# A change to a kernel

A Trainium2 kernel in raw Bass. Each change is traced through the code before it is run; then its result is given, and at the end why.

## The inputs

From the reference program:

~~~python
D_MODEL = 1024
BATCH = 1
SEQ = 512
DEPTH = 2
DEC_BATCH = 8
DEC_SEQ = 4
PAST_LEN = 4096
PAGE_SIZE = 128
D_FF = 2816
ML_HEADS = 4
ML_DK = 128
ML_DV = D_MODEL // ML_HEADS
GLA_HEADS = 4
GLA_DK = 128
GLA_DV = D_MODEL // GLA_HEADS
GLA_RANK = 16
GLA_TAU = 16.0
LRU_WIDTH = D_MODEL
LRU_BLOCKS = 8
LRU_BW = LRU_WIDTH // LRU_BLOCKS
LRU_C = 8.0
CONV_W = 4
CHUNK = 64
N_BRANCH = 3
EPS = 1e-6
ML_QK = ML_HEADS * ML_DK
GLA_QK = GLA_HEADS * GLA_DK
SPLITS = (ML_QK, ML_QK, D_MODEL, D_MODEL, 2 * ML_HEADS, GLA_QK, GLA_QK, D_MODEL, D_MODEL, GLA_RANK, LRU_WIDTH, LRU_WIDTH, N_BRANCH * D_MODEL)
D_IN = ML_QK * 2 + D_MODEL * 2 + 2 * ML_HEADS + GLA_QK * 2 + D_MODEL * 2 + GLA_RANK + LRU_WIDTH * 2 + N_BRANCH * D_MODEL
kernel_name = 'hybrid_mlstm_gla_rglru_macaron_step'
F32 = jnp.float32
~~~

The reference program's inputs, by name, type and shape:

~~~text
x_prompt: float32 [1, 512, 1024]
x_sample: float32 [8, 4, 1024]
state_mlstm_C: float32 [2, 8, 4, 256, 128]
state_mlstm_n: float32 [2, 8, 4, 128]
state_mlstm_m: float32 [2, 8, 4]
state_gla_S: float32 [2, 8, 4, 128, 256]
state_lru_h: float32 [2, 8, 1024]
state_lru_conv: float32 [2, 8, 3, 1024]
norm_ffn1: float32 [2, 1024]
w_ffn1_in: float32 [2, 1024, 5632]
w_ffn1_out: float32 [2, 2816, 1024]
norm_mix: float32 [2, 1024]
w_in: float32 [2, 1024, 11288]
b_ml_if: float32 [2, 8]
g_ml_norm: float32 [2, 1024]
w_gla_lr2: float32 [2, 16, 512]
b_gla_gate: float32 [2, 512]
g_gla_norm: float32 [2, 1024]
w_conv: float32 [2, 4, 1024]
b_conv: float32 [2, 1024]
w_lru_a: float32 [2, 8, 128, 128]
b_lru_a: float32 [2, 1024]
w_lru_i: float32 [2, 8, 128, 128]
b_lru_i: float32 [2, 1024]
lru_lambda: float32 [2, 1024]
w_out: float32 [2, 1024, 1024]
norm_ffn2: float32 [2, 1024]
w_ffn2_in: float32 [2, 1024, 5632]
w_ffn2_out: float32 [2, 2816, 1024]
norm_final: float32 [1024]
~~~

## The kernel

This version passes the check below. Parts that the changes do not touch are left out, as marked.

~~~python
from contextlib import ExitStack
import concourse.bass as bass
from concourse import mybir
F32 = mybir.dt.float32
F32R = mybir.dt.float32r
I32 = mybir.dt.int32
ALU = mybir.AluOpType
ACT = mybir.ActivationFunctionType
ds = bass.ds
P = 128
D = 1024
KT = D // P
DEPTH = 2
T = 512
SEQS, TS = 8, 4
NS = SEQS * TS
N = T + NS
HALF = N // 2
FF = 2816
HEADS = 4
DK = 128
DV = D // HEADS
C = 128
NC = T // C
EPS = 1e-6
NEG = -1e30
LEVELS = [64, 32, 16, 8, 4, 2, 1]
NL = len(LEVELS)
SM = DV + P
NLS = 2
FF_HALVES = [12, 10]
assert sum(FF_HALVES) * P == FF
W_SLOT = 2048
FFN_BLOCKS = sum(FF_HALVES) + 2 * KT
FFN_TILES = 2 * sum(FF_HALVES) + 2 * KT
HEAD_BLOCKS, HEAD_TILES = 4, 8
LRU_BLOCKS, LRU_TILES = 3, 6
MIX_BLOCKS = 2 * HEADS * HEAD_BLOCKS + KT // 2 * LRU_BLOCKS
GATE_TILES = 2
MIX_TILES = GATE_TILES + 2 * HEADS * HEAD_TILES + KT // 2 * LRU_TILES
OUT_BLOCKS, OUT_TILES = KT // 2, KT
BLK_MIX = FFN_BLOCKS
BLK_OUT = BLK_MIX + MIX_BLOCKS
BLK_FFN2 = BLK_OUT + OUT_BLOCKS
LAYER_BLOCKS = BLK_FFN2 + FFN_BLOCKS
TILE_MIX = FFN_TILES
TILE_OUT = TILE_MIX + MIX_TILES
TILE_FFN2 = TILE_OUT + OUT_TILES
LAYER_TILES = TILE_FFN2 + FFN_TILES
V_MIX, V_FFN2, V_NEXT, V_GML, V_GGLA = 0, 8, 16, 24, 32
V_CONV, V_BCONV, V_BA, V_BI, V_LAM, V_BGLA = 40, 72, 80, 88, 96, 104
V_COLS = 108
V_FIRST = DEPTH * V_COLS
V_ALL = V_FIRST + KT
GATE_W = KT * P
STORES = 2 + HEADS * 3 + HEADS * 2 + 4
def spread(ap, dim, n):
    shape = list(ap.shape)
    shape[dim] = n
    return ap.broadcast_to(shape)
class Chain:
    def __init__(self, eng, sem, ready):
        self.eng, self.sem, self.ready, self.n = eng, sem, ready, 0
        self.spare = eng.alloc_register(f"{sem.name}_spare")
        eng.reg_mov(self.spare, 1)
    def hold(self):
        self.eng.reg_alu(self.spare, self.spare, 1, ALU.max)
    def end(self):
        self.eng.wait_ge(self.ready, self.spare)
    def restart(self):
        self.hold()
        self.eng.sem_clear(self.sem)
        self.n = 0
    def link(self, ins):
        self.n += 1
        ins.then_inc(self.sem, 1)
        self.eng.wait_ge(self.sem, self.n)
CONST_LOADS = 21
def trunk(nc, x_T, w_up1, w_down1, w_mix, w_gates, w_o, w_up2, w_down2, vec, b_if, w_lr2, w_ra, w_ri, consts, level_masks,
          m0, c0, n0, s0, h0, conv0, o_y, o_pc, o_pm, o_ps, o_ph, o_pconv,
          o_sc, o_sn, o_sm, o_ss, o_sh, o_sconv, rows_dram):
    with ExitStack() as ctx:
        def sb(name, shape, dt=F32, where=ctx):
            return where.enter_context(nc.sbuf_tensor(name, shape, dt))
        def sem(name):
            return ctx.enter_context(nc.semaphore(name))
        x = sb("x", [P, KT, N])
        xh = sb("xh", [P, KT, N], F32R)
        xl = sb("xl", [P, KT, N], F32R)
        stage = sb("stage", [P, 2, W_SLOT])
        wh = sb("wh", [P, 2, W_SLOT], F32R)
        wl = sb("wl", [P, 2, W_SLOT], F32R)
        V = sb("vectors", [P, V_ALL])
        ones = sb("ones", [P, P])
        ident = sb("ident", [P, P])
        eps_t = sb("eps_t", [P, 1])
        one_t = sb("one_t", [P, 1])
        zero_t = sb("zero_t", [P, 1])
        acc = sb("acc", [P, N])
        sq = sb("sq", [P, N])
        xg = sb("xg", [P, N])
        sd = sb("sd", [P, N])
        rstd = sb("rstd", [P, N])
        sdT = sb("sdT", [P, 5])
        rstdT = sb("rstdT", [P, 5])
        c8 = sb("c8", [P, DEPTH * KT])
        nc8 = sb("nc8", [P, DEPTH * KT])
        masks = sb("masks", [P, NL, P], I32)
        neg_p = sb("neg_p", [P, P])
        neg_s = sb("neg_s", [NS, NS])
        seqm = sb("seqm", [P, SEQS])
        seq0 = sb("seq0", [P, SEQS])
        wSs = sb("wSs", [P, NS])
        pick = sb("pick", [P, 2, NS])
        reset = sb("reset", [P, N])
        bif = sb("bif", [HEADS, DEPTH, 2])
        m0t = sb("m0t", [HEADS, DEPTH, SEQS])
        t8 = sb("t8", [P, SEQS])
        m_out = sb("m_out", [HEADS, 1 + SEQS])
        ff = ExitStack()
        hh = sb("hh", [P, FF_HALVES[0], N], F32R, ff)
        hl = sb("hl", [P, FF_HALVES[0], N], F32R, ff)
        gwh, gwl = (t[:, FF_HALVES[1]:FF_HALVES[0], :].rearrange("p t n -> p (t n)")[:, 0:GATE_W] for t in (hh, hl))
# ... lines 124 to 130 left out
        heads = ExitStack()
        qT = sb("qT", [P, N], where=heads)
        kT = sb("kT", [P, N], where=heads)
        qs = sb("qs", [P, N], where=heads)
        val = sb("val", [P, NC + 1, DV + P], where=heads)
        seven = sb("seven", [P, NL, N], where=heads)
        wS = sb("wS", [P, N], where=heads)
        Kw = sb("Kw", [P, NC, P], where=heads)
        Kf = sb("Kf", [P, P], where=heads)
        w1 = sb("w1", [P, 1], where=heads)
        K4 = sb("K4", [P, P], F32R, heads)
# ... lines 142 to 144 left out
        CS = sb("CS", [P, SEQS, DV], where=heads)
# ... lines 146 to 173 left out
        def psum(name, shape):
            return ctx.enter_context(nc.psum_tensor(name, shape, F32))
        pair = [psum("stream_a", [P, 2, 512]), psum("stream_b", [P, 2, 512])]
        Q = psum("mix", [P, 4, 512])
        const_loaded = sem("const_loaded")
        x_loaded = [sem("x_loaded_0"), sem("x_loaded_1")]
        vec_loaded = sem("vec_loaded")
# ... lines 181 to 205 left out
        dve_chain, act_chain = sem("dve_chain"), sem("act_chain")
# ... lines 207 to 220 left out
        b_fac, b_ring, b_took = sem("b_factors"), sem("b_ring_full"), sem("b_ring_took")
# ... lines 222 to 232 left out
        glr = xg[64:80, :]
        kh, bc, eb = sq, acc, sd
        rr, aa = sd, (sq, xg)
        first_sq = (sq, xg)
        def halves(ap):
            return ap.rearrange("p (a b) -> p a b", a=2)
        def banks(p):
            return p[:, :, 0:HALF]
        block = ctx.enter_context(nc.Block())
        @block.sync
        def _(sp):
            sp.dma_start(V[:], vec).then_inc(vec_loaded, 16)
            sp.dma_start(x[:, KT // 2:KT, :], x_T[:, KT // 2:KT, :]).then_inc(x_loaded[1], 16)
            def load(n, slot, src):
                sp.wait_ge(split_done, n + 1)
                width = src.shape[1]
                sp.dma_start(stage[:, slot, 0:width], src).then_inc(block_loaded[slot], 16)
            def ffn(L, first, w_up, w_down, gates=False):
                n = L * LAYER_BLOCKS + first
# ... lines 252 to 281 left out
        def _(pool):
            pool.memset(eps_t[:], EPS)
            pool.memset(zero_t[:], 0.0)
            pool.memset(wSs[:], 0.0)
            pool.memset(seq0[:], 0.0)
            pool.memset(pick[:], 0.0)
            pool.memset(one_t[:], 1.0).then_inc(split_done, 2)
            pool.memset(rstdT[:], 1.0).then_inc(tile_done, 2)
            pool.memset(sdT[:], 1.0).then_inc(init_done, 1)
            pool.wait_ge(x_loaded[1], 16)
            col = 0
            for dst, rows, copies in ((ident, P, 1), (ones, P, 1), (neg_p, P, 1), (neg_s, NS, 1),
                                      (seqm, NS, P // NS), (reset, P, 1)):
                width = dst.shape[1]
                for g in range(copies):
                    pool.dma_start(dst[g * rows:(g + 1) * rows, :],
                                   consts[0:rows, col:col + width]).then_inc(const_loaded, 16)
                if dst is seqm:
                    pool.wait_ge(init_done, 1)
                    pool.dma_start(seq0[0:NS, :], consts[0:NS, col:col + width]).then_inc(const_loaded, 16)
                col += width
            for s_ in range(SEQS):
                g, h, tok = s_ % 4, s_ // 4, s_ * TS
                pool.dma_start(pick[g * NS:(g + 1) * NS, h, tok:tok + TS],
                               consts[0:NS, tok:tok + TS]).then_inc(const_loaded, 16)
            pool.dma_start(masks[:], level_masks).then_inc(const_loaded, 16)
            pool.dma_start(bif[:], b_if).then_inc(const_loaded, 16)
            pool.dma_start(m0t[:], m0).then_inc(const_loaded, 16)
        @block.tensor
        def _(pe):
            def three_pass(out, lhs, rhs, first, last):
                (lh, ll), (rh, rl) = lhs, rhs
                for a, b, f, z in ((lh, rh, first, False), (ll, rh, False, False), (lh, rl, False, last)):
                    mm = [pe.matmul(out(h), a(h), b(h), start=f, stop=z) for h in range(2)]
                return mm[-1]
            def block_ready(n):
                pe.wait_ge(split_done, n + 3)
            def tile(t, slot, k_tiles, width, col, act=(xh, xl), weights=(wh, wl), late=None, fresh=None,
                     count=1, ks=None):
                p = pair[slot]
                ks = ks or range(k_tiles)
# ... lines 323 to 336 left out
            def norm_squares():
                pe.wait_ge(const_loaded, 16 * CONST_LOADS)
                for h in range(2):
                    mm = pe.matmul(Q[:, h, 0:HALF], ones[:], acc[:, h * HALF:(h + 1) * HALF], start=True, stop=True)
                return mm
            def ffn_in_block(L, n, t, j, norm=None):
                block_ready(n)
                tile(t, 0, KT, 2 * P, 0, weights=(wh[:, j], wl[:, j]), fresh=norm)
                if norm is not None:
                    pe.wait_ge(acc_ready, norm)
                    norm_squares().then_inc(norm_sum, 1)
                tile(t + 1, 1, KT, 2 * P, P, weights=(wh[:, j], wl[:, j]))
            def ffn(L, first, first_tile, h_base, norm):
                n = L * LAYER_BLOCKS + first
                t = L * LAYER_TILES + first_tile
                hd = L * (2 * sum(FF_HALVES)) + h_base
                for half, tiles in enumerate(FF_HALVES):
                    start = 0
                    if half == 0:
                        for j in range(2):
                            ffn_in_block(L, n + j, t + 2 * j, j, norm if j == 0 else None)
                        start = 1
                    with pe.Fori(start, tiles // 2) as i:
# ... lines 360 to 368 left out
            def value_tiles(t, j):
                for which, starts in enumerate(([c * C for c in range(NC)], [N - C])):
                    pe.wait_ge(tile_free, t + which + 1)
                    for c, tok in enumerate(starts):
                        out = pair[which][:, c // 2, c % 2 * DV:(c % 2 + 1) * DV]
                        for k in range(KT):
                            for a, b, f, z in ((xh, wh, k == 0, False), (xl, wh, False, False),
                                               (xh, wl, False, k == KT - 1)):
                                mm = pe.matmul(out, a[:, k, tok:tok + C], b[:, j, k * DV:(k + 1) * DV],
                                               start=f, stop=z)
                    mm.then_inc(tile_done, 1)
            def pair_block(n, t, j, after_first=None, inside=((), ())):
                block_ready(n)
                for e in range(2):
                    done = 0
                    for k, between in inside[e]:
                        tile(t + e, e, KT, 2 * P, e * P, weights=(wh[:, j], wl[:, j]), ks=range(done, k))
                        between()
                        done = k
                    tile(t + e, e, KT, 2 * P, e * P, weights=(wh[:, j], wl[:, j]), ks=range(done, KT))
                    if after_first and e == 0:
                        after_first()
            def gate_block(L):
                pe.wait_ge(gate_split, L + 1)
                tile(L * LAYER_TILES + (TILE_MIX + 1), 1, KT, P, 0, weights=(gwh, gwl), count=GATE_TILES,
                     fresh=L * (3 * KT) + 2 * KT)
                pe.wait_ge(acc_ready, L * (3 * KT) + 2 * KT)
                norm_squares()
                for c in range(NC + 1):
                    tok = c * C if c < NC else N - C
                    mm = pe.matmul(Q[:, 2, c:c + 1], acc[:, tok:tok + C], ones[:, 0:1], start=True, stop=True)
                mm.then_inc(norm_sum, 1)
            def state_reads(b_, done):
                for s_ in range(SEQS):
                    g, h = s_ % 4, s_ // 4
                    mm = pe.matmul(Q[g * NS:(g + 1) * NS, b_, h * DV:(h + 1) * DV], qs[:, T:N], CS[:, s_, :],
                                   start=True, stop=True)
                mm.then_inc(done, 1)
            def sample_states(b_, v, out_col):
                for h in range(2):
                    c0_ = h * DV + v * P
                    mm = pe.matmul(Q[:, b_, out_col:out_col + NS], hsq[:, 0, c0_:c0_ + P], pick[:, h, :],
                                   start=False, stop=h == 1, skip_group_check=True)
                return mm
            def sample_updates(pair_, b_, done):
                for e in range(2):
                    mm = pe.matmul(Q[:, b_, e * DV:(e + 1) * DV], Kws[:, 2 * pair_ + e, :], V4[:],
                                   start=True, stop=True)
                mm.then_inc(done, 1)
            def column_sum(src, b_, done):
                for h in range(2):
                    mm = pe.matmul(Q[:, b_ + h, 0:HALF], ones[:], src[:, h * HALF:(h + 1) * HALF], start=True, stop=True)
                mm.then_inc(done, 1)
            def mlstm_head(L, i, first=False):
                B = L * HEADS + i
# ... lines 424 to 439 left out
                pe.transpose(Q[0:NS, 2, NS:NS + P], kT[:, sm], ident[:])
                mm = pe.matmul(Q[0:NS, 2, 0:NS], kT[:, sm], qT[:, sm], start=True, stop=True)
                if first:
                    pe.wait_ge(a_row, L + 1)
                    for c in range(NC + 1):
                        row = merged[0:HEADS, 3, :]
                        m = C if c < NC else NS
                        mm = pe.matmul(Q[0:m, 2, 200 + c * HEADS:200 + (c + 1) * HEADS], row[:, c * C:c * C + m],
                                       ident[0:HEADS, 0:HEADS], start=True, stop=True)
                mm.then_inc(a_scores, 1)
                def updates():
                    pe.wait_ge(a_kw, B + 1)
                    for c in range(NC):
                        pe.matmul(Q[:, c, 0:DV + P], Kw[:, c, :], val[:, c, :], start=True, stop=True).then_inc(a_u, 1)
                def sample_out(v):
                    pe.matmul(Q[:, 3, SM + v * NS:SM + (v + 1) * NS], val[:, NC, v * P:(v + 1) * P],
                              wSs[:], start=True, stop=False, skip_group_check=True)
                    if v < 2:
                        sample_states(3, v, SM + v * NS)
                def reads():
                    pe.wait_ge(a_cs, B * 32 + 32)
                    pe.wait_ge(a_c, B * NC + NC)
                    state_reads(3, a_rd)
                pair_block(n + 2, t + 4, 0, updates, ((), ((KT - 2, reads),)))
                def over_chunks(v):
                    vs = slice(v * P, (v + 1) * P)
                    for c in range(NC):
                        sl = slice(c * C, (c + 1) * C)
                        mm = pe.matmul(Q[:, v, sl], val[:, c, vs], wS[:, sl], start=True, stop=c == 0)
                        if c:
                            mm = pe.matmul(Q[:, v, sl], Cst[:, c - 1, vs], qs[:, sl], start=False, stop=True)
                    return mm
                over_chunks(2)
                pe.wait_ge(a_rows_read, B + 1)
# ... lines 474 to 476 left out
                pe.matmul(Q[:, 3, SM + 2 * NS:SM + 3 * NS], ones[:], qn[:], start=False, stop=True,
                          skip_group_check=True)
                pe.matmul(Q[:, 3, SM + 3 * NS:SM + 3 * NS + SEQS], Kf[:], seq0[:],
                          start=True, stop=True).then_inc(a_den, 1)
                over_chunks(0)
                over_chunks(1).then_inc(a_out, 1)
                def mean():
                    pe.wait_ge(a_h, B + 1)
                    column_sum(wS, 0, a_mean)
                    pe.wait_ge(a_keys, B + 1)
                    sample_updates(0, 2, a_us)
                    sample_updates(1, 3, a_us)
                def third():
                    pe.wait_ge(head_samples, taken + 1)
                    sample_updates(2, 2, a_us)
# ... lines 492 to 496 left out
            def decays(B, b_):
                pe.wait_ge(b_lr, B * 16 + 16)
                for h in range(2):
                    mm = pe.matmul(Q[:, b_ + h, 0:HALF], lr2[64:80, :], xg[64:80, h * HALF:(h + 1) * HALF],
                                   start=True, stop=True)
                mm.then_inc(b_z, 1)
            def gla_head(L, i, first=False, last=False):
                B = L * HEADS + i
                n = L * LAYER_BLOCKS + i * HEAD_BLOCKS + (BLK_MIX + HEADS * HEAD_BLOCKS)
                t = L * LAYER_TILES + i * HEAD_TILES + (TILE_MIX + GATE_TILES + HEADS * HEAD_TILES)
                if first:
                    pe.wait_ge(root_done, L * (2 * HEADS) + HEADS + 1 + i)
                    decays(B, 0)
                pair_block(n, t, 0)
                block_ready(n + 1)
                value_tiles(t + 2, 1)
                sm = slice(T, N)
                def ring(r):
                    if r >= 4:
                        pe.wait_ge(b_took, B * 10 + (r - 3))
                    return r % 4
                def scores():
                    pe.wait_ge(b_fac, B + 1)
                    pe.wait_ge(root_done, L * (2 * HEADS) + HEADS + 1 + i)
                    for r in range(NL + 1):
                        q = ring(r)
                        for c in range(NC):
                            sl = slice(c * C, (c + 1) * C)
                            lhs, rhs = (kT[:, sl], qT[:, sl]) if r == 0 else (seven[:, r - 1, sl], seven[:, r - 1, sl])
                            mm = pe.matmul(Q[:, q, sl], lhs, rhs, start=True, stop=True)
                        mm.then_inc(b_ring, 1)
                    q = ring(NL + 1)
                    for c in range(NC):
                        sl = slice(c * C, (c + 1) * C)
                        mm = pe.transpose(Q[:, q, sl], kh[:, sl], ident[:])
                    mm.then_inc(b_ring, 1)
                    q = ring(NL + 2)
                    pe.transpose(Q[0:NS, q, P:2 * P], kh[:, sm], ident[:])
                    pe.matmul(Q[0:NS, q, 0:NS], kT[:, sm], qT[:, sm], start=True, stop=True)
                    for e in range(NLS):
                        lv = seven[:, NL - NLS + e, sm]
                        mm = pe.matmul(Q[0:NS, q, (e + 1) * NS:(e + 2) * NS], lv, lv, start=True, stop=True)
                    mm.then_inc(b_ring, 1)
                pair_block(n + 2, t + 4, 0, scores)
                pe.wait_ge(b_took, B * 10 + 10)
                for c in range(NC):
                    pe.matmul(Q[:, c, 0:DV], Kw[:, c, :], val[:, c, 0:DV], start=True, stop=True).then_inc(b_u, 1)
                def chunk_outputs(v):
                    vs = slice(v * P, (v + 1) * P)
                    for c in range(NC):
                        sl = slice(c * C, (c + 1) * C)
                        mm = pe.matmul(Q[:, v, sl], val[:, c, vs], wS[:, sl], start=True, stop=c == 0)
                        if c:
                            mm = pe.matmul(Q[:, v, sl], Cst[:, c - 1, vs], qs[:, sl], start=False, stop=True)
                    return mm
                def outputs():
                    pe.wait_ge(b_c, B * NC + NC)
                    if not last:
                        decays(B + 1, 2)
                    chunk_outputs(0)
# ... lines 557 to 578 left out
            def lru_pair(L, i, j2):
# ... lines 580 to 582 left out
                def gates(j):
                    if j2 == 0 and j == 0:
                        pe.wait_ge(l_w, L * 64 + i * 32 + 32)
                    pe.wait_ge(l_xc, pr * 2 + (j + 1))
                    pe.wait_ge(l_sig, pr * 2 + (j + 1))
                    for w_, b_ in ((wra, 0), (wri, 2)):
                        for h in range(2):
                            mm = pe.matmul(Q[:, b_ + h, 0:HALF], w_[:, 2 * j2 + j, :], xc[:, j, h * HALF:(h + 1) * HALF],
                                           start=True, stop=True)
                    mm.then_inc(l_ri, 1)
                s0_ = j2 % 2
                pair_block(n, t, s0_)
                pair_block(n + 1, t + 2, 1 - s0_, lambda: gates(0))
                gates(1)
                pair_block(n + 2, t + 4, s0_)
            with pe.Fori(0, DEPTH) as L:
                ffn(L, 0, 0, 0, L * (3 * KT) + KT)
# ... lines 600 to 623 left out
        def _(act):
            chain = Chain(act, act_chain, init_done)
            act.dma_start(x[:, 0:KT // 2, :], x_T[:, 0:KT // 2, :]).then_inc(x_loaded[0], 16)
            act.wait_ge(init_done, 1)
            def ln_1p_exp_neg_abs(dst, src, done):
                chain.link(act.activation(dst, src, ACT.Abs))
                chain.link(act.activation(dst, dst, ACT.Exp, scale=-1.0))
                act.activation(dst, dst, ACT.Ln, bias=one_t[0:dst.shape[0], :]).then_inc(done, 1)
            def split_hi(nh, slot, through, width):
                act.wait_ge(block_loaded[slot], nh * 16 + 16)
                act.wait_ge(tile_done, through + 3)
                act.activation(wh[:, slot, 0:width], stage[:, slot, 0:width], ACT.Copy).then_inc(hi_done, 1)
            def high_part(m, g_col):
                act.activation(xh[:, m, :], x[:, m, :], ACT.Copy, scale=V[:, ds(g_col, 1)]).then_inc(xh_ready, 1)
# ... lines 638 to 648 left out
            def decay_rates():
                for l in range(DEPTH):
                    ln_1p_exp_neg_abs(c8[:, l * KT:(l + 1) * KT],
                                      V[:, l * V_COLS + V_LAM:l * V_COLS + V_LAM + KT], c8_in)
            def norm_root(k, tokens_too=False):
                act.wait_ge(norm_sum, k + 1)
                if tokens_too:
                    act.activation(sdT[:], Q[:, 2, 0:NC + 1], ACT.Sqrt, bias=eps_t[:], scale=1.0 / D)
                act.activation(halves(sd[:]), banks(Q[:, 0:2]), ACT.Sqrt, bias=eps_t[:],
                               scale=1.0 / D).then_inc(sd_ready, 1)
            def tile_taken(t):
                act.wait_ge(tile_free, t + 3)
            def squares(t, m, g_col):
                tile_taken(t)
                high_part(m, g_col)
                act.activation(sq[:], x[:, m, :], ACT.Square).then_inc(sq_ready, 1)
# ... lines 665 to 669 left out
                    def up(i, width):
                        for j in range(2):
                            tj = i * 4 + (t + 2 * j)
                            tile_taken(tj)
                            act.activation(sg[:], gs[:], ACT.Silu).then_inc(silu_done, 1)
                            split_hi(i + (nh + 1), j, tj + 1, width)
# ... lines 676 to 685 left out
                    def down(i, width):
                        for j in range(2):
                            if half == 1:
                                squares(i * 2 + (t + j), i * 2 + j, g_col + i * 2 + j)
                            if width:
                                split_hi(i + (nh + 1), j, i * 2 + (t + j), width)
# ... lines 692 to 695 left out
            def gate_tiles(t):
                for v in range(2):
                    if v:
                        yield
                    tile_taken(t + v)
                    act.activation(Gm[:, v, :], tg[:], ACT.Sigmoid).then_inc(gate_act, 1)
                for v in range(2):
                    yield
                    tile_taken(t + 2 + v)
                    act.activation(tg[:], tg[:], ACT.Sigmoid).then_inc(gate_act, 1)
            def head_root():
                act.activation(halves(hsq[:, 1, :]), banks(Q[:, 0:2]), ACT.Sqrt, bias=eps_t[:],
                               scale=1.0 / DV).then_inc(root_done, 1)
            def load_rows(i):
                act.dma_start(RB[:, 0:3, :].rearrange("p a b -> p (a b)"),
                              spread(rows_dram[ds(i, 1), 0:3 * N], 0, P)).then_inc(a_rows, 16)
            def mlstm_head(L, i, first=False, last=False):
                B = L * HEADS + i
# ... lines 714 to 754 left out
            def log_decays(L, i):
                B = L * HEADS + i
                act.wait_ge(b_zin, B + 1)
                if i + 1 < HEADS:
                    act.dma_start(lr2[64:80, :], w_lr2[L, i + 1]).then_inc(b_lr, 16)
                chain.restart()
                ln_1p_exp_neg_abs(seven[:, 1, :], seven[:, 0, :], b_ln)
            def gla_head(L, i):
                B = L * HEADS + i
# ... lines 764 to 775 left out
                act.activation(eb[:], bc[:], ACT.Exp, scale=inv)
                act.activation(kh[:], kh[:], ACT.Exp, scale=inv).then_inc(b_exp, 1)
                split_hi(nh + 1, 1, t + 3, 2 * D)
                gates = gate_tiles(t + 4)
# ... lines 780 to 816 left out
                def gelu(v):
                    tile_taken(t + 2 + v)
                    act.activation(lyg[:, v, :], lyg[:, v, :], ACT.Gelu_apprx_tanh).then_inc(l_act, 1)
                def split(b):
                    split_hi(nh + (3 * j2 + b) // 2, (3 * j2 + b) % 2, t + 2 * b - 3, 2 * D)
# ... lines 822 to 831 left out
            def mix(L):
# ... lines 833 to 859 left out
                for dst, src in ((o_ph[L], ph), (o_sh[L], sh), (o_pconv[L], pcv), (o_sconv[L], scv)):
                    act.dma_start(dst, src[:]).then_inc(state_stored, 16)
                with act.Fori(0, OUT_BLOCKS // 2) as i:
                    for j in range(2):
# ... lines 864 to 874 left out
        def _(dve):
# ... lines 876 to 879 left out
            def tile_ready(t):
                dve.wait_ge(tile_done, t + 3)
            def take(t, slot, dst, scale=None):
                tile_ready(t)
                if scale is None:
                    ins = tt_(halves(dst), banks(pair[slot]), rs2, ALU.mult)
                else:
                    ins = stt(halves(dst), banks(pair[slot]), scale, rs2, ALU.mult, ALU.mult)
                ins.then_inc(tile_free, 1)
                dve.wait_ge(tile_free, t + 3)
            def split_lo(n, slot, width):
                dve.wait_ge(hi_done, n + 1)
                tt_(wl[:, slot, 0:width], stage[:, slot, 0:width], wh[:, slot, 0:width].bitcast(F32),
                    ALU.subtract).then_inc(split_done, 1)
            def prepare(m, g_col, n_sq, squares=sq):
                dve.wait_ge(xh_ready, n_sq + 1)
                stt(xl[:, m, :], x[:, m, :], V[:, ds(g_col, 1)], xh[:, m, :].bitcast(F32), ALU.mult, ALU.subtract)
                dve.wait_ge(sq_ready, n_sq + 1)
                tt_(acc[:], acc[:], squares[:], ALU.add).then_inc(acc_ready, 1)
                dve.wait_ge(acc_ready, n_sq + 1)
            def residual(t, slot, m, scale):
                tile_ready(t)
                stt(halves(x[:, m, :]), banks(pair[slot]), scale, halves(x[:, m, :]),
                    ALU.mult, ALU.add).then_inc(tile_free, 1)
                dve.wait_ge(tile_free, t + 3)
            def clear_acc():
                chain.restart()
                link(dve.memset(acc[:], 0.0))
            def reciprocal_norm(k):
                dve.wait_ge(sd_ready, k + 1)
                chain.restart()
                link(dve.reciprocal(rstd[:], sd[:]))
# ... lines 912 to 941 left out
                    def down(i, width):
                        chain.restart()
                        for j in range(2):
                            residual(i * 2 + (t + j), j, i * 2 + j, 0.5)
                            if half == 1:
                                prepare(i * 2 + j, g_col + i * 2 + j, norm * KT + i * 2 + (KT + j))
                            if width:
                                split_lo(i * 2 + (n + 2 + j), j, width)
# ... lines 950 to 969 left out
            def decay_rates():
                dve.wait_ge(c8_in, DEPTH)
                for l in range(DEPTH):
                    s_ = slice(l * KT, (l + 1) * KT)
                    lam = V[:, l * V_COLS + V_LAM:l * V_COLS + V_LAM + KT]
                    link(ts_(t8[:, 0:KT], lam, -1.0, 0.0, ALU.mult, ALU.max))
                    link(tt_(t8[:, 0:KT], t8[:, 0:KT], c8[:, s_], ALU.add))
                    link(ts_(c8[:, s_], t8[:, 0:KT], -8.0, None, ALU.mult))
                    link(ts_(nc8[:, s_], t8[:, 0:KT], 8.0, None, ALU.mult))
            def gate_rows(L):
                R = [merged[0:HEADS, r, :] for r in range(KT)]
# ... lines 981 to 1012 left out
            def take_values(t):
                take_prompt_values(t)
                take_sample_values(t + 1)
            def take_prompt_values(t):
                tile_ready(t)
                tt_(val[:, 0:NC, 0:DV], pair[0][:].rearrange("p a (b v) -> p (a b) v", b=2),
                    spread(rstdT[:, 0:NC].unsqueeze(2), 2, DV), ALU.mult).then_inc(tile_free, 1)
                dve.wait_ge(tile_free, t + 3)
            def take_sample_values(t):
                tile_ready(t)
                v_ = val[0:NS, NC, 0:DV]
                ts_(v_, pair[1][C - NS:C, 0, 0:DV], rstdT[C - NS:C, NC:NC + 1], None, ALU.mult).then_inc(tile_free, 1)
                dve.wait_ge(tile_free, t + 3)
            def four_parts(dst, src, high, low):
                for g in high:
                    ins = dve.tensor_copy(dst[g * NS:(g + 1) * NS], src)
                link(ins)
                for g in low:
                    ins = tt_(dst[g * NS:(g + 1) * NS], src, dst[0:NS].bitcast(F32), ALU.subtract)
                link(ins)
            def masked_keys(src):
                four_parts(V4, val[0:NS, NC, 0:DV], (0, 1), (2, 3))
                four_parts(K4, src, (0, 2), (1, 3))
                return tt_(Kws[:], spread(K4[:].bitcast(F32).unsqueeze(1), 1, SEQS), spread(seqm[:].unsqueeze(2), 2, P),
                           ALU.mult)
            def take_gate(L, i, t, slot, v, acts, kind, g_col, between=None):
                take(t, slot, tg[:])
                if between:
                    between()
                dve.wait_ge(gate_act, acts + 1)
                if kind == "silu":
                    link(tt_(Gm[:, v, :], Gm[:, v, :], tg[:], ALU.mult))
                if kind == "branch":
                    link(stt(Gm[:, v, :], Gm[:, v, :], V[:, ds(g_col, 1)], tg[:], ALU.mult, ALU.mult))
            def states(c_, width, dec, b_of, up, done, base):
                dve.wait_ge(up, base + (c_ + 1))
                src = Q[:, b_of(c_), 0:width]
                if c_ == 0:
                    ins = dve.tensor_copy(Cst[:, 0, 0:width], src)
                else:
                    ins = stt(Cst[:, c_, 0:width], Cst[:, c_ - 1, 0:width], dec(c_), src, ALU.mult, ALU.add)
                ins.then_inc(done, 1)
                dve.wait_ge(done, base + (c_ + 1))
            def sample_states(decay, pair_, b_, updated, B, number):
                dve.wait_ge(updated, B * 4 + (pair_ + 1))
                for e in range(2):
                    s_ = 2 * pair_ + e
                    k = T + s_ * TS + TS - 1
                    ins = stt(CS[:, s_, :], CS[:, s_, :], decay[:, k:k + 1], Q[:, b_, e * DV:(e + 1) * DV],
                              ALU.mult, ALU.add)
                ins.then_inc(head_samples, 1)
                dve.wait_ge(head_samples, number * 4 + (pair_ + 2))
            def square_sum(squared, k, done):
                dve.wait_ge(squared, k + 1)
                tt_(hsq[:, 0, :], hsq[:, 0, :], hsq[:, 1, :], ALU.add).then_inc(done, 1)
                dve.wait_ge(done, k + 1)
# ... lines 1069 to 1082 left out
            def mlstm_head(L, i, first=False):
                B = L * HEADS + i
# ... lines 1085 to 1117 left out
                tt_(Kw[:], Q[:, 1, :].rearrange("p (c t) -> p c t", c=NC),
                    spread(exv[:, :, C - 1:C], 2, P), ALU.mult).then_inc(a_kw, 1)
                dve.wait_ge(a_kw, B + 1)
                masked_keys(Kf[0:NS]).then_inc(a_keys, 1)
                dve.wait_ge(a_keys, B + 1)
                dve.wait_ge(a_cs, B * 32 + 32)
# ... lines 1124 to 1142 left out
                dve.wait_ge(a_out, B + 1)
                link(tt_(Hh[:, :, 0:T], Q[:, 0:2, :], spread(tg[:, 0:T].unsqueeze(1), 1, 2), ALU.mult))
                tt_(wS[:], Hh[:, 0, :], Hh[:, 1, :], ALU.add).then_inc(a_h, 1)
                take_gate(L, i, t + 6, 0, 0, acts + 2, "branch", gcol)
                dve.wait_ge(a_mean, B + 1)
# ... lines 1148 to 1158 left out
            def take_decays(L, i, b_):
                z = seven[:, 0, :]
                dve.wait_ge(b_z, L * HEADS + i + 1)
                ts_(halves(z), banks(Q[:, b_:b_ + 2]), V[:, ds(L * V_COLS + i + V_BGLA, 1)], None, ALU.add).then_inc(b_zin, 1)
            def sum_decays(L, i):
                z, l_, la = seven[:, 0, :], seven[:, 1, :], seven[:, 2, :]
                dve.wait_ge(b_ln, L * HEADS + i + 1)
                link(stt(la, z, 0.0, l_, ALU.min, ALU.subtract))
                link(dve.tensor_tensor_scan(bc[:], reset[:], la, 0.0, ALU.mult, ALU.add))
            def gla_head(L, i, first=False, last=False):
                B = L * HEADS + i
# ... lines 1170 to 1173 left out
                gcol = L * V_COLS + i * 2 + V_GGLA
                chain.restart()
                if first:
                    take_decays(L, i, 0)
                take(t, 0, qT[:], DK ** -0.5)
                if first:
                    sum_decays(L, i)
                for l in range(NL):
                    h_ = LEVELS[l]
                    m_ = N if l >= NL - NLS else T
                    bv = bc[:, 0:m_].rearrange("p (n a h) -> p n a h", a=2, h=h_)
                    ev = seven[:, l, 0:m_].rearrange("p (n a h) -> p n a h", a=2, h=h_)
                    mid = spread(bv[:, :, 0, h_ - 1:h_], 2, h_)
                    tt_(ev[:, :, 1, :], bv[:, :, 1, :], mid, ALU.subtract)
                    ins = tt_(ev[:, :, 0, :], mid, bv[:, :, 0, :], ALU.subtract)
                link(ins)
                bp = bc[:, 0:T].rearrange("p (c t) -> p c t", c=NC)
                bs = bc[:, T:N].rearrange("p (c t) -> p c t", c=SEQS)
                tt_(kh[:, 0:T].rearrange("p (c t) -> p c t", c=NC), spread(bp[:, :, C - 1:C], 2, C), bp, ALU.subtract)
                tt_(kh[:, T:N].rearrange("p (c t) -> p c t", c=SEQS), spread(bs[:, :, TS - 1:TS], 2, TS), bs,
                    ALU.subtract).then_inc(b_diff, 1)
                take(t + 1, 1, kT[:])
                split_lo(n + 2, 0, 2 * D)
                dve.wait_ge(b_exp, B + 1)
                for l in range(NL):
                    if l == NL // 2:
                        take_prompt_values(t + 2)
                    h_ = LEVELS[l]
                    m_ = N if l >= NL - NLS else T
                    ev = seven[:, l, 0:m_].rearrange("p (n a h) -> p n a h", a=2, h=h_)
                    for a, src in ((1, qT), (0, kT)):
                        sv = src[:, 0:m_].rearrange("p (n a h) -> p n a h", a=2, h=h_)
                        tt_(ev[:, :, a, :], ev[:, :, a, :], sv[:, :, a, :], ALU.mult)
                tt_(qs[:], qT[:], eb[:], ALU.mult)
                link(tt_(kh[:], kh[:], kT[:], ALU.mult))
                take_sample_values(t + 3)
                dve.memset(t8[:], 0.0).then_inc(b_fac, 1)
                split_lo(n + 3, 1, 2 * D)
                take_gate(L, i, t + 4, 0, 0, acts, "silu", None)
                def ring(r):
                    dve.wait_ge(b_ring, B * 10 + (r + 1))
                def level(r):
                    ring(r)
                    av = wS[:, 0:T].rearrange("p (c t) -> p c t", c=NC)
                    src = Q[:, r % 4, :].rearrange("p (c t) -> p c t", c=NC)
                    if r == 0:
                        ins = tt_(av, src, spread(ident[:].unsqueeze(1), 1, NC), ALU.mult)
                    else:
                        chain.hold()
                        ins = dve.copy_predicated(av, spread(masks[:, r - 1, :].unsqueeze(1), 1, NC), src)
                    ins.then_inc(b_took, 1)
                    dve.wait_ge(b_took, B * 10 + (r + 1))
                for r in range(NL + 1):
                    level(r)
                ring(8)
                dve.tensor_copy(Kw[:], Q[:, 0, :].rearrange("p (c t) -> p c t", c=NC)).then_inc(b_took, 1)
                ring(9)
                As = wSs[0:NS]
                link(tt_(As, Q[0:NS, 1, 0:NS], ident[0:NS, 0:NS], ALU.mult))
                for e in range(NLS):
                    link(dve.copy_predicated(As, masks[0:NS, NL - NLS + e, 0:NS], Q[0:NS, 1, (e + 1) * NS:(e + 2) * NS]))
                dve.tensor_copy(Kf[0:NS], Q[0:NS, 1, P:2 * P]).then_inc(b_took, 1)
                dve.wait_ge(b_took, B * 10 + 10)
                take_gate(L, i, t + 5, 1, 1, acts + 1, "silu", None)
                split_lo(n + 4, 0, 2 * D)
                for c in range(NC):
                    states(c, DV, lambda c_: eb[:, c_ * C + C - 1:(c_ + 1) * C], lambda c_: c_, b_u, b_c, B * NC)
                if not last:
                    take_decays(L, i + 1, 2)
                masked_keys(Kf[0:NS]).then_inc(b_keys, 1)
                dve.wait_ge(b_keys, B + 1)
                merge_head(HEADS - 1 if first else i - 1, first, number - 1)
                take_gate(L, i, t + 6, 0, 0, acts + 2, "branch", gcol)
                dve.wait_ge(b_out, B + 1)
                dve.tensor_copy(Hh[:, :, 0:T], Q[:, 0:2, :])
                dve.wait_ge(b_outs, B + 1)
                dve.tensor_copy(Hh[:, :, T:N], Q[:, 2, 0:2 * NS].rearrange("p (v t) -> p v t", v=2)).then_inc(b_h, 1)
                sample_states(eb, 0, 3, b_us, B, number)
                square_sum(b_sq, B, b_sqs)
                def between():
                    sample_states(eb, 1, 2, b_us, B, number)
                    sample_states(eb, 2, 3, b_us, B, number)
                    if not last:
                        sum_decays(L, i + 1)
# ... lines 1258 to 1261 left out
            def lru_pair(L, i, j2, before):
                pr = L * (KT // 2) + i * 2 + j2
                n = L * LAYER_BLOCKS + i * (2 * LRU_BLOCKS) + (BLK_MIX + 2 * HEADS * HEAD_BLOCKS + LRU_BLOCKS * j2)
                t = L * LAYER_TILES + i * 12 + (TILE_MIX + GATE_TILES + 2 * HEADS * HEAD_TILES + 6 * j2)
                chain.restart()
                def at(j):
                    return i * 4 + (2 * j2 + j)
                def take_x(j):
                    tile_ready(t + j)
                    tt_(lxp[:, j, 3:3 + HALF], pair[j][:, 0, 0:HALF], rstd[:, 0:HALF], ALU.mult)
                    tt_(lxp[:, j, 3 + HALF:3 + T], pair[j][:, 1, 0:T - HALF], rstd[:, HALF:T], ALU.mult)
                    tt_(lxs[:, j, :, 3:3 + TS],
                        pair[j][:, 1, T - HALF:HALF].rearrange("p (s t) -> p s t", t=TS),
                        rstd[:, T:N].rearrange("p (s t) -> p s t", t=TS), ALU.mult).then_inc(tile_free, 1)
                    dve.wait_ge(tile_free, t + (j + 3))
                    dve.wait_ge(l_vec, L * 32 + 32)
                    link(dve.tensor_copy(lxs[:, j, :, 0:3], cv0[:, at(j), :, :]))
# ... lines 1279 to 1293 left out
                def recur(j):
# ... lines 1295 to 1301 left out
                    link(tt_(ii[:, j], ii[:, j], tt[:, j], ALU.mult))
                    starts = slice(T, N, TS)
                    link(tt_(t8[:], aa[j][:, starts], h0t[:, at(j), :], ALU.mult))
                    link(tt_(ii[:, j, starts], ii[:, j, starts], t8[:], ALU.add))
# ... lines 1306 to 1309 left out
                def take_y(v):
                    take(t + 2 + v, v, lyg[:, v, :])
                def split(b):
                    split_lo(n + b, (3 * j2 + b) % 2, 2 * D)
# ... lines 1314 to 1330 left out
                def merge(v):
                    dve.wait_ge(l_act, pr * 4 + (3 + v))
                    link(tt_(tt[:, v], tt[:, v], lyg[:, v, :], ALU.mult))
                    link(tt_(tt[:, v], tt[:, v], hseq[:, v, :], ALU.mult))
                    link(tt_(tt[:, v], tt[:, v], merged[:, at(v), :], ALU.add))
                    link(dve.tensor_copy(mh[:, at(v), :], tt[:, v]))
                    tt_(ml[:, at(v), :], tt[:, v], mh[:, at(v), :].bitcast(F32), ALU.subtract).then_inc(m_ready, 1)
                    dve.wait_ge(m_ready, pr * 2 + (v + 1))
# ... lines 1339 to 1398 left out
    def up(w):
        w = w.reshape(DEPTH, KT, P, 2, FF // P, P)
        return w.transpose(0, 4, 2, 1, 3, 5).reshape(DEPTH, FF // P, P, 2 * D)
    def down(w):
        w = w.reshape(DEPTH, FF // P, P, KT, P).transpose(0, 3, 2, 1, 4)
        b = np.zeros((DEPTH, 2 * KT, P, FF_HALVES[0] * P), f)
        first = 0
        for h, n in enumerate(FF_HALVES):
            b[:, h * KT:(h + 1) * KT, :, 0:n * P] = w[:, :, :, first:first + n].reshape(DEPTH, KT, P, n * P)
            first += n
        return b
    def blocks(w):
        n = w.shape[2] // (2 * P)
        return w.reshape(DEPTH, KT, P, n, 2 * P).transpose(0, 3, 2, 1, 4).reshape(DEPTH, n, P, 2 * D)
# ... lines 1413 to 1430 left out
    def feat(v):
        return v.reshape(DEPTH, -1, P).transpose(0, 2, 1)
# ... lines 1433 to 1462 left out
_OUTS = {
# ... lines 1464 to 1468 left out
def kernel(**inputs):
# ... lines 1470 to 1475 left out
    for name, v in _layout(inputs).items():
        arrays[f"in_{name}"] = v
        args[name] = nc.dram_tensor(f"in_{name}", v.shape, mb.dt.from_np(v.dtype), kind="ExternalInput").ap()
    for name, shape in _OUTS.items():
        args[name] = nc.dram_tensor(f"out_{name}", shape, mb.dt.float32, kind="ExternalOutput").ap()
    args["rows_dram"] = nc.dram_tensor("rows_scratch", (HEADS, 4 * N), mb.dt.float32, kind="Internal").ap()
# ... lines 1482 to 1497 left out
~~~

## The check

Each version is built for the chip and then run in the instruction-level simulator with its race detector on. The run must end, and the outputs must be finite and agree with the reference within bounds. A version can fail by a data race, a semaphore race, a deadlock, NaN or inf, wrong values, a read of memory that it has not written, or a refusal by the build. The simulator fills memory that was never written with NaN and refuses most reads of bytes that still belong to an earlier tile.

## Change 1, to the kernel above

~~~diff
--- before.py
+++ after.py
@@ -28,6 +28,8 @@
 NL = len(LEVELS)
 SM = DV + P
 NLS = 2
+G = 32
+NIN = sum(h < G for h in LEVELS)
 FF_HALVES = [12, 10]
 assert sum(FF_HALVES) * P == FF
 W_SLOT = 2048
@@ -75,7 +77,7 @@
         self.n += 1
         ins.then_inc(self.sem, 1)
         self.eng.wait_ge(self.sem, self.n)
-CONST_LOADS = 21
+CONST_LOADS = 20 + 2 * (P // G)
 def trunk(nc, x_T, w_up1, w_down1, w_mix, w_gates, w_o, w_up2, w_down2, vec, b_if, w_lr2, w_ra, w_ri, consts, level_masks,
           m0, c0, n0, s0, h0, conv0, o_y, o_pc, o_pm, o_ps, o_ph, o_pconv,
           o_sc, o_sn, o_sm, o_ss, o_sh, o_sconv, rows_dram):
@@ -105,7 +107,9 @@
         rstdT = sb("rstdT", [P, 5])
         c8 = sb("c8", [P, DEPTH * KT])
         nc8 = sb("nc8", [P, DEPTH * KT])
-        masks = sb("masks", [P, NL, P], I32)
+        masks = sb("masks", [P, NIN, G], I32)
+        ident_g = sb("ident_g", [P, G])
+        inner = sb("inner", [P, NC, G])
         neg_p = sb("neg_p", [P, P])
         neg_s = sb("neg_s", [NS, NS])
         seqm = sb("seqm", [P, SEQS])
@@ -304,7 +308,10 @@
                 g, h, tok = s_ % 4, s_ // 4, s_ * TS
                 pool.dma_start(pick[g * NS:(g + 1) * NS, h, tok:tok + TS],
                                consts[0:NS, tok:tok + TS]).then_inc(const_loaded, 16)
-            pool.dma_start(masks[:], level_masks).then_inc(const_loaded, 16)
+            for g in range(P // G):
+                rows = slice(g * G, (g + 1) * G)
+                pool.dma_start(masks[rows], level_masks[rows, NL - NIN:NL, rows]).then_inc(const_loaded, 16)
+                pool.dma_start(ident_g[rows], consts[rows, rows]).then_inc(const_loaded, 16)
             pool.dma_start(bif[:], b_if).then_inc(const_loaded, 16)
             pool.dma_start(m0t[:], m0).then_inc(const_loaded, 16)
         @block.tensor
@@ -511,34 +518,38 @@
                 block_ready(n + 1)
                 value_tiles(t + 2, 1)
                 sm = slice(T, N)
-                def ring(r):
-                    if r >= 4:
-                        pe.wait_ge(b_took, B * 10 + (r - 3))
-                    return r % 4
                 def scores():
                     pe.wait_ge(b_fac, B + 1)
                     pe.wait_ge(root_done, L * (2 * HEADS) + HEADS + 1 + i)
-                    for r in range(NL + 1):
-                        q = ring(r)
+                    for c in range(NC):
+                        for l, groups in ((0, (0, 1)), (1, (0, 2))):
+                            for g in groups:
+                                k0, q0 = c * C + g * G, c * C + (g // (2 - l) * (2 - l) + 2 - l if l else 2) * G
+                                q1 = q0 + LEVELS[l]
+                                mm = pe.matmul(Q[g * G:(g + 1) * G, 0, q0:q1], seven[:, l, k0:k0 + G],
+                                               seven[:, l, q0:q1], start=True, stop=True)
+                    mm.then_inc(b_ring, 1)
+                    for r in range(NIN + 1):
+                        lhs, rhs = (kT, qT) if r == 0 else (seven[:, NL - NIN + r - 1, :],) * 2
                         for c in range(NC):
-                            sl = slice(c * C, (c + 1) * C)
-                            lhs, rhs = (kT[:, sl], qT[:, sl]) if r == 0 else (seven[:, r - 1, sl], seven[:, r - 1, sl])
-                            mm = pe.matmul(Q[:, q, sl], lhs, rhs, start=True, stop=True)
-                        mm.then_inc(b_ring, 1)
-                    q = ring(NL + 1)
+                            for g in range(P // G):
+                                k0, o = c * C + g * G, r % 4 * P + c * G
+                                mm = pe.matmul(Q[g * G:(g + 1) * G, 1 + r // 4, o:o + G], lhs[:, k0:k0 + G],
+                                               rhs[:, k0:k0 + G], start=True, stop=True)
+                        if r == 3:
+                            mm.then_inc(b_ring, 1)
+                    pe.transpose(Q[0:NS, 2, 2 * P:3 * P], kh[:, sm], ident[:])
+                    pe.matmul(Q[0:NS, 2, 3 * P:3 * P + NS], kT[:, sm], qT[:, sm], start=True, stop=True)
+                    for e in range(NLS):
+                        lv = seven[:, NL - NLS + e, sm]
+                        mm = pe.matmul(Q[0:NS, 2, 3 * P + (e + 1) * NS:3 * P + (e + 2) * NS], lv, lv, start=True, stop=True)
+                    mm.then_inc(b_ring, 1)
                     for c in range(NC):
                         sl = slice(c * C, (c + 1) * C)
-                        mm = pe.transpose(Q[:, q, sl], kh[:, sl], ident[:])
-                    mm.then_inc(b_ring, 1)
-                    q = ring(NL + 2)
-                    pe.transpose(Q[0:NS, q, P:2 * P], kh[:, sm], ident[:])
-                    pe.matmul(Q[0:NS, q, 0:NS], kT[:, sm], qT[:, sm], start=True, stop=True)
-                    for e in range(NLS):
-                        lv = seven[:, NL - NLS + e, sm]
-                        mm = pe.matmul(Q[0:NS, q, (e + 1) * NS:(e + 2) * NS], lv, lv, start=True, stop=True)
+                        mm = pe.transpose(Q[:, 3, sl], kh[:, sl], ident[:])
                     mm.then_inc(b_ring, 1)
                 pair_block(n + 2, t + 4, 0, scores)
-                pe.wait_ge(b_took, B * 10 + 10)
+                pe.wait_ge(b_took, B + 1)
                 for c in range(NC):
                     pe.matmul(Q[:, c, 0:DV], Kw[:, c, :], val[:, c, 0:DV], start=True, stop=True).then_inc(b_u, 1)
                 def chunk_outputs(v):
@@ -1211,29 +1222,39 @@
                 split_lo(n + 3, 1, 2 * D)
                 take_gate(L, i, t + 4, 0, 0, acts, "silu", None)
                 def ring(r):
-                    dve.wait_ge(b_ring, B * 10 + (r + 1))
-                def level(r):
-                    ring(r)
-                    av = wS[:, 0:T].rearrange("p (c t) -> p c t", c=NC)
-                    src = Q[:, r % 4, :].rearrange("p (c t) -> p c t", c=NC)
-                    if r == 0:
-                        ins = tt_(av, src, spread(ident[:].unsqueeze(1), 1, NC), ALU.mult)
-                    else:
+                    dve.wait_ge(b_ring, B * 4 + (r + 1))
+                def chunks(ap):
+                    return ap.rearrange("p (c t) -> p c t", c=NC)
+                def compact(r):
+                    return chunks(Q[:, 1 + r // 4, r % 4 * P:(r % 4 + 1) * P])
+                av = chunks(wS[:, 0:T])
+                if first:
+                    link(dve.memset(wS[:, 0:T], 0.0))
+                ring(0)
+                src = chunks(Q[:, 0, :])
+                for rows, cols_ in ((slice(0, 2 * G), slice(2 * G, P)), (slice(0, G), slice(G, 2 * G)),
+                                    (slice(2 * G, 3 * G), slice(3 * G, P))):
+                    dve.tensor_copy(av[rows, :, cols_], src[rows, :, cols_])
+                ring(1)
+                link(tt_(inner[:], compact(0), spread(ident_g[:].unsqueeze(1), 1, NC), ALU.mult))
+                for r in range(1, NIN + 1):
+                    if r == 4:
+                        ring(2)
                         chain.hold()
-                        ins = dve.copy_predicated(av, spread(masks[:, r - 1, :].unsqueeze(1), 1, NC), src)
-                    ins.then_inc(b_took, 1)
-                    dve.wait_ge(b_took, B * 10 + (r + 1))
-                for r in range(NL + 1):
-                    level(r)
-                ring(8)
-                dve.tensor_copy(Kw[:], Q[:, 0, :].rearrange("p (c t) -> p c t", c=NC)).then_inc(b_took, 1)
-                ring(9)
+                    link(dve.copy_predicated(inner[:], spread(masks[:, r - 1, :].unsqueeze(1), 1, NC), compact(r)))
+                for g in range(P // G):
+                    rows = slice(g * G, (g + 1) * G)
+                    dve.tensor_copy(av[rows, :, rows], inner[rows])
+                ring(3)
+                dve.tensor_copy(Kw[:], chunks(Q[:, 3, :]))
                 As = wSs[0:NS]
-                link(tt_(As, Q[0:NS, 1, 0:NS], ident[0:NS, 0:NS], ALU.mult))
+                s0_ = 3 * P
+                link(tt_(As, Q[0:NS, 2, s0_:s0_ + NS], ident[0:NS, 0:NS], ALU.mult))
                 for e in range(NLS):
-                    link(dve.copy_predicated(As, masks[0:NS, NL - NLS + e, 0:NS], Q[0:NS, 1, (e + 1) * NS:(e + 2) * NS]))
-                dve.tensor_copy(Kf[0:NS], Q[0:NS, 1, P:2 * P]).then_inc(b_took, 1)
-                dve.wait_ge(b_took, B * 10 + 10)
+                    link(dve.copy_predicated(As, masks[0:NS, NIN - NLS + e, 0:NS],
+                                             Q[0:NS, 2, s0_ + (e + 1) * NS:s0_ + (e + 2) * NS]))
+                dve.tensor_copy(Kf[0:NS], Q[0:NS, 2, 2 * P:3 * P]).then_inc(b_took, 1)
+                dve.wait_ge(b_took, B + 1)
                 take_gate(L, i, t + 5, 1, 1, acts + 1, "silu", None)
                 split_lo(n + 4, 0, 2 * D)
                 for c in range(NC):
~~~

### Trace

1. The diff, hunk by hunk.
- Constants: `G = 32`; `NIN` counts 16, 8, 4, 2, 1, so 5.
- `CONST_LOADS` becomes 20 + 2·4 = 28.
- `masks` shrinks to [128, 5, 32]; new SBUF tensors `ident_g` [128, 32] and `inner` [128, 4, 32].
- Pool: one `masks` DMA becomes four, plus four `ident_g` DMAs, all on `const_loaded`.
- PE `scores`: the bank ring goes; levels 64 and 32 write `Q` bank 0, compact levels banks 1 and 2, sample parts bank 2, key transposes bank 3; four `b_ring` increments per head; the wait becomes `b_took >= B + 1`.
- DVE: `ring` base `B * 4`; memset of `wS` on the first head; copies into `av`; `inner`; one `b_took` increment per head.

2. Does 28 match the loads? ident 1, ones 1, neg_p 1, neg_s 1, seqm 4, seq0 1, reset 1, pick 8, bif 1, m0t 1 give 20. With the old mask load that is the old 21; with 8 new loads it is 28, and `pe.wait_ge(const_loaded, 16 * CONST_LOADS)` waits for 448, the full count. DVE reads `ident_g` and `masks` after `ring(1)`, which follows PE matmuls issued after that wait. `ident` takes columns 0..127 of `consts`, so `consts[rows, rows]` is a 32×32 identity block. All four row groups are written. SBUF per partition: `masks` falls from 3584 to 640 bytes, the new tensors add 128 + 512, so the total shrinks.

3. Indices of the cross-group matmuls. The expression parses as `(g // (2 - l) * (2 - l) + 2 - l) if l else 2`. For l = 0: q0 = c·128 + 64, width 64, key groups 0 and 1 at partitions 0..31 and 32..63. For l = 1: g + 1, so g = 0 gives columns 32..63 and g = 2 gives columns 96..127, width 32. For c = 3, l = 1, g = 2: k0 = 448, q0 = 480, q1 = 512. In `seven`, half `a = 0` holds `kT` and `a = 1` holds `qT`, so lhs is keys and rhs queries in every case. DVE copies rows 0..63 × columns 64..127, rows 0..31 × 32..63, rows 64..95 × 96..127: exactly the written blocks, so no unwritten PSUM is read.

4. Do the many `start=True` matmuls in one bank spoil each other? The Trainium skill, PSUM — Partial Sum Buffer, states that the first-matmul flag clears written-bits and leaves data, and that column tiles may share a bank on disjoint partitions. Every matmul here is a one-instruction group, so nothing accumulates. Outputs start at partitions 0, 32, 64, 96, the form `state_reads` also uses with `g * NS`; contraction is 128 rows from partition 0, so no row tiling arises.

5. Compact levels. r = 0..3 go to bank 1 at column r·128 + c·32; r = 4, 5 to bank 2, columns 0..255; the sample transpose to 256..383; sample scores to 384..479, below 512. Level index is `NL - NIN + r - 1`: r = 1 gives 2 (h = 16), r = 5 gives 6; `masks[:, r - 1]` is loaded from level 2 + (r − 1), the same. Sample masks `NIN - NLS + e` are 3, 4, that is levels 5, 6 as before, rows 0..31 by columns 0..31. `compact(r)` is [128, 4, 32], matching `inner` and the spread masks. The contents of `level_masks` are left out.

6. Bank conflicts and counts. Increments: value B·4+1 after bank 0, +2 at `r == 3` after bank 1, +3 after all of bank 2, +4 after bank 3. For B = 0: 1..4; for B = 7: 29..32; DVE waits for the same values. The Trainium skill, TensorE: Matmul & The Clock Gate, states that matmuls finish in program order, so each increment covers its group. DVE reads bank 0 while PE writes 1..3, bank 1 after `ring(1)`, bank 2 first at r = 4 behind `ring(2)`, bank 3 behind `ring(3)`. No bank is shared in time. Entry is still gated by `b_fac` and `root_done` for all four banks, which the old ring also entered without a `b_took` wait for r < 4.

7. Among the removed waits are the PE `b_took` ring waits and the DVE waits in `level`. No bank is reused inside `scores`, so the former have nothing to guard. The latter ordered successive writes of `av`; the writes of `inner` are now each under `link`. `ring(2)` follows a `link` wait, and `chain.hold()` comes after it, before the next instruction.

8. What tells PE that the copies are done? One increment remains, on `dve.tensor_copy(Kf[0:NS], ...)`. The copies into `av` (three, then four) and into `Kw` carry none. The three early copies precede linked instructions; the four diagonal copies and the `Kw` copy precede `link(tt_(As, ...))` and two more links, then the `Kf` copy. The PSUM page gives VectorE's queue as strict FIFO and says an attached increment fires on completion; it does not spell out that an earlier instruction's writes have landed. The order rests on a later VectorE completion covering earlier ones, with three waited completions in between. PE then reads `Kw` and overwrites banks 0..3 after `pe.wait_ge(b_took, B + 1)`. The copies write disjoint blocks of `av`, and `inner` is read after its last link.

9. Who writes the blocks below the diagonal of `wS`? The old level 0 rewrote all of `av`; now six 32×32 blocks per chunk are written only by `link(dve.memset(wS[:, 0:T], 0.0))` under `if first`. mLSTM writes `wS` in full (`tt_(wS[:], Hh[:, 0, :], Hh[:, 1, :], ALU.add)`), and the memset clears that once per layer. For heads 1..3 the zeros must survive. In the printed GLA lines `wS` is only read by `chunk_outputs`; the GLA sum of squares goes through `hsq` in `square_sum`, and `head_root` writes `hsq[:, 1, :]`. The tails of `gla_head`, `outputs` and `merge_head` are left out, so a further write to `wS` cannot be ruled out from the printed lines.

10. Is the memset ordered after PE's last read, `column_sum(wS, 0, a_mean)`? DVE waits `a_mean >= B + 1` in the last mLSTM head, before GLA starts. For later heads the copies into `av` follow `dve.wait_ge(b_out, B + 1)` of the previous head and `ring(0)`; the link orders memset before the copies. `inner` in the next head is rewritten only after that head's many waits.

11. Weighing. No printed line gives a certain fault. Ranked possibilities: stale non-zero data in the lower blocks of `wS` from an unseen write (wrong values), then a race report on the unsignalled copies of step 8. The riskiest new access is PE's read of the lower blocks of `wS` on heads 1..3, closed by the memset under `if first` with no printed writer after it. The forecast is a pass.

Verdict before the run: it passes the check (chance of passing: 74 in 100).

### Result

The version passed the check. It also gave the right result on a Trainium2 chip.

## Why change 1 passed

A near version failed with a data race:

~~~text
PsumBankConflict: PSUM bank conflict (core 0): DVE READ(mix) and the earlier PE WRITE(mix) both use PSUM bank 6, partitions 0-31, and nothing orders them: the earlier instruction is PE instruction #5501 and engine DVE is only synchronized with PE instructions through #5496.
Prior Instruction I-3238 :  PE Matmult out=[dt.float32@mix_set+1280:[[2048, 32], [1, 128]]] in=[dt.float32@ident_set:[[128, 128], [1, 128]], dt.float32@sq_set+512:[[544, 128], [1, 32]]] start_tensor_calc=True stop_tensor_calc=True is_transpose=True tile_size=(128, 32) tile_position=(0, 0) 
[cut]
~~~

From that version to this one:

~~~diff
--- before.py
+++ after.py
@@ -537,10 +537,6 @@
                                 mm = pe.matmul(Q[g * G:(g + 1) * G, 1 + r // 4, o:o + G], lhs[:, k0:k0 + G],
                                                rhs[:, k0:k0 + G], start=True, stop=True)
-                        if r in (3, NIN):
+                        if r == 3:
                             mm.then_inc(b_ring, 1)
-                    for c in range(NC):
-                        sl = slice(c * C, (c + 1) * C)
-                        mm = pe.transpose(Q[:, 3, sl], kh[:, sl], ident[:])
-                    mm.then_inc(b_ring, 1)
                     pe.transpose(Q[0:NS, 2, 2 * P:3 * P], kh[:, sm], ident[:])
                     pe.matmul(Q[0:NS, 2, 3 * P:3 * P + NS], kT[:, sm], qT[:, sm], start=True, stop=True)
@@ -548,4 +544,8 @@
                         lv = seven[:, NL - NLS + e, sm]
                         mm = pe.matmul(Q[0:NS, 2, 3 * P + (e + 1) * NS:3 * P + (e + 2) * NS], lv, lv, start=True, stop=True)
+                    mm.then_inc(b_ring, 1)
+                    for c in range(NC):
+                        sl = slice(c * C, (c + 1) * C)
+                        mm = pe.transpose(Q[:, 3, sl], kh[:, sl], ident[:])
                     mm.then_inc(b_ring, 1)
                 pair_block(n + 2, t + 4, 0, scores)
@@ -1223,5 +1223,5 @@
                 take_gate(L, i, t + 4, 0, 0, acts, "silu", None)
                 def ring(r):
-                    dve.wait_ge(b_ring, B * 5 + (r + 1))
+                    dve.wait_ge(b_ring, B * 4 + (r + 1))
                 def chunks(ap):
                     return ap.rearrange("p (c t) -> p c t", c=NC)
@@ -1241,4 +1241,5 @@
                     if r == 4:
                         ring(2)
+                        chain.hold()
                     link(dve.copy_predicated(inner[:], spread(masks[:, r - 1, :].unsqueeze(1), 1, NC), compact(r)))
                 for g in range(P // G):
@@ -1247,5 +1248,4 @@
                 ring(3)
                 dve.tensor_copy(Kw[:], chunks(Q[:, 3, :]))
-                ring(4)
                 As = wSs[0:NS]
                 s0_ = 3 * P
~~~

The tightest place is `Q` bank 2. Levels r = 4, 5 fill columns 0..255, and the sample transpose and scores fill 256..479 on partitions 0-31. The Trainium skill, PSUM — Partial Sum Buffer, gives the rule: two engines on one bank and quadrant at once collide, even at disjoint columns. The message applies the same rule.

Here the third `mm.then_inc(b_ring, 1)` sits on the last sample matmul, so `ring(2)` under `if r == 4` holds VectorE back until every write to that bank is done.

The near version incremented at `if r in (3, NIN)`, then issued four transposes to bank 3 and only then `pe.transpose(Q[0:NS, 2, 2 * P:3 * P], kh[:, sm], ident[:])`. The message fits: `mix_set+1280` is 2·512 + 256, `sq_set+512` is `kh` at `T`, and bank 6 is bank 2 of `mix` after the four `stream_a` and `stream_b` banks. #5501 lies five after #5496, matching those four transposes plus this one.

The reader is cut from the message; it is likely the `copy_predicated` of `compact(4)`. The extra `ring(4)` guarded only the later sample reads. The same transpose stands in the passing version, ahead of the increment. A chip run of the near version is not shown.

The trace in hindsight. Step 6 decided it: the third increment follows all writes to bank 2, and the first read waits behind `ring(2)`. Step 11 ranked the lower blocks of `wS` as riskiest; the near version's run points to bank 2.

Step 9 rested on the left-out tails of `gla_head`, `outputs` and `merge_head`, and step 5 on the unseen `level_masks`; right values in the simulator and on the chip settle both for these inputs. Step 8 assumed that a later VectorE completion covers earlier writes: the detector accepted it and one chip result agrees, which is no guarantee. Step 6 argued entry to the banks from the old ring, and step 7 left the purpose of `chain.hold()` unexplained.

To carry over. When a change packs several results into one PSUM bank, list every TensorE write to that bank and quadrant, and check that the increment that releases the first VectorE read sits on the last of them or on a later TensorE matmul, transpose or drain (not on a trailing nop), or that TensorE waits for VectorE's reads before each write that comes later; disjoint columns do not separate the two engines.
